# A change to a kernel

A Trainium2 kernel in raw Bass. Each change is traced through the code before it is run; then its result is given, and at the end why.

## The inputs

From the reference program:

~~~python
D_MODEL = 1024
BATCH = 1
SEQ = 256
DEPTH = 1
ATTN_HEADS = 8
ATTN_KV_HEADS = 2
ATTN_HEAD_DIM = 128
IDX_HEADS = 4
IDX_HEAD_DIM = 64
TOPK_MAX = 256
Q_BLOCK = 128
ROPE_THETA = 500000.0
ROPE_FRACTION = 4
SSD_EXPAND = 2
SSD_D_INNER = SSD_EXPAND * D_MODEL
SSD_HEAD_DIM = 64
SSD_HEADS = SSD_D_INNER // SSD_HEAD_DIM
SSD_GROUPS = 4
SSD_STATE = 128
SSD_CONV = 4
SSD_CHUNK = 128
SSD_CONV_CH = SSD_D_INNER + 2 * SSD_GROUPS * SSD_STATE
MEM_LEN = 256
MEM_HEADS = 4
MEM_HEAD_DIM = D_MODEL // MEM_HEADS
PEER_HEADS = 8
PEER_N_KEYS = 128
PEER_N_EXPERTS = PEER_N_KEYS * PEER_N_KEYS
PEER_KEY_DIM = 128
PEER_TOPK = 16
PEER_TOKEN_BLOCK = 128
N_BRANCHES = 2
EPS = 1e-6
IN_SPLIT_SIZES = (
    ATTN_HEADS * ATTN_HEAD_DIM,
    ATTN_KV_HEADS * ATTN_HEAD_DIM,
    ATTN_KV_HEADS * ATTN_HEAD_DIM,
    IDX_HEADS * IDX_HEAD_DIM,
    IDX_HEAD_DIM,
    IDX_HEADS,
    SSD_D_INNER,
    SSD_CONV_CH,
    SSD_HEADS,
    N_BRANCHES * D_MODEL,
)
GRID_W = 64
CTX_LEN = 256
def setup_inputs(seed=0):
    out = dict(first_inputs(seed))
    for name, value in second_inputs(seed + 1).items():
        if name != "x":
            out[name + "_2"] = value
    return out
def setup_inputs(seed=0):
    import zlib
    import numpy as np
    out = dict(_drawn_inputs(seed))
    spreads = {}
    factors = {'d_skip': 4.212,
     'ssd_norm_g': 3.249,
     'norm_cross_g': 7.531,
     'norm_mem_g': 6.914,
     'norm_ffn_g': 21.568,
     'norm_final_g': 7.733,
     'ctx_2': 47.303,
     'c_ctx_2': 30.348,
     'hg_norm_2': 11.442,
     'sgu_norm_g_2': 9.429,
     'sgu_norm_b_2': 50.197,
     'b_spatial_2': 10.561,
     'conv_b_2': 35.52,
     'norm_ffn_2': 5.251}
    for name, (base, spread) in spreads.items():
        noise = np.random.default_rng([zlib.crc32(name.encode()), seed]).standard_normal(out[name].shape)
        drawn = base * np.exp(spread * noise) if base else spread * noise
        out[name] = __import__('jax').numpy.asarray(drawn.astype(out[name].dtype))
    for name, factor in factors.items():
        out[name] = (out[name] * factor).astype(out[name].dtype)
    return out
~~~

## The kernel

This version passes the check below. Parts that the changes do not touch are left out, as marked.

~~~python
from contextlib import ExitStack
import itertools
import numpy as np
import concourse.bass as bass
from concourse import mybir
P = 128
T = 256
TT = T // P
D = 1024
KC = D // P
EPS = 1e-6
TWO_PI = [6.28125, float(np.float32(2 * np.pi - 6.28125) // 2**-20 * 2**-20), 0.0]
# ... lines 13 to 16 left out
QH, KVH, DH = 8, 2, 128
IH, IDH = 4, 64
TOPK = T // 4
SH, SP_, SG, SN = 32, 64, 4, 128
SD = SH * SP_
MH, MD = 4, 256
# ... lines 23 to 88 left out
E0 = {}
# ... lines 90 to 136 left out
class Banks:
    def __init__(self):
# ... lines 139 to 141 left out
        self.next = 0
    def job(self, *name, bank=None):
        b = self.next if bank is None else bank
        self.next = (b + 1) % 8
        self.fills[b] += 1
        self.at[name] = (b, self.fills[b])
    def loop(self, name, turns, width, banks=None):
# ... lines 149 to 151 left out
        for j in range(width):
            self.per[(name, j)] = used.count(used[j])
            self.fills[used[j]] += turns - 1
def plan_banks():
    B = Banks()
    B.start = {}
# ... lines 158 to 173 left out
    for t in range(TT):
        for r in range(2):
            B.job("idx", t, r)
    B.loop("gate", 2, 8)
    for t in range(TT):
# ... lines 179 to 184 stand in the diff
            for m in range(2):
                B.job("PTr", 0, m)
        if n == 6:
            for kv in range(KVH):
                B.job("oT", 0, kv)
# ... lines 190 to 201 left out
                B.job("xsTr", t, 0)
    groups = [(c, g) for c in range(TT) for g in range(SG)]
    turns = itertools.cycle((1, 2, 3, 4, 5, 6, 0))
    def turn(*name):
# ... lines 206 to 213 stand in the diff
                    turn("mT", t, h)
        if k in (0, 1, 2):
            for t in range(TT):
                turn("xsTr", t, k + 1)
# ... lines 218 to 221 left out
        if k >= 1:
            c, g = groups[k - 1]
            turn("yd", c, g)
# ... lines 225 to 360 left out
def bc(ap, axis, n):
    ap = ap.unsqueeze(axis)
    shape = list(ap.shape)
    shape[axis] = n
    return ap.to_broadcast(shape)
class Count:
    def __init__(self, sem):
        self.sem, self.n = sem, 0
    def by(self, ins, n=1):
        ins.then_inc(self.sem, n)
        self.n += n
        return self.n
class Chain:
    def __init__(self, eng, sem):
        self.eng, self.c = eng, Count(sem)
    def __call__(self, ins):
        self.eng.wait_ge(self.c.sem, self.c.by(ins))
def build(nc, A):
    B = plan_banks()
    with ExitStack() as ctx:
# ... lines 381 to 387 left out
        def sem(name):
            return ctx.enter_context(nc.semaphore(name))
        ps = ctx.enter_context(nc.psum_tensor("banks", [P, 8, 512], F32))
        bank_full = [sem(f"bank_full{b}") for b in range(8)]
        bank_free = [sem(f"bank_free{b}") for b in range(8)]
# ... lines 393 to 396 left out
        scratch = sb("scratch", [P, 2048])
# ... lines 398 to 428 left out
        h0 = sb("state_from_context", [P, 2, HH, P])
        mods = sb("modulation", [P, 48, 2])
        modsb = sb("modulation_sums", [P, 64])
        small = sb("small", [P, 1024])
        column_onehots = sb("column_onehots", [P, 2, 4, P])
# ... lines 434 to 439 stand in the diff
        h_in = [sem(f"units_loaded{s}") for s in range(4)]
        in_x = [sem(f"x_loaded{t}") for t in range(TT)]
        in_small = sem("rows_loaded")
        in_mem = sem("mem_loaded")
# ... lines 444 to 454 stand in the diff
            oc_ready gdiag x3_ready ffn_center ffn_gelu x4_ready out_ready act_step dve_step zeros_ready warm_zeros
            neg_a m_hi_ready m_lo_ready at_hi_ready at_lo_ready y_hi_ready y_lo_ready mg_hi_ready
            mg_lo_ready a2_hi_ready a2_lo_ready co_hi_ready plain_used y_seeded hi_begun a3_hi_ready
            a3_lo_ready x3_hi_ready x3_lo_ready hi_ready hi_used lo_ready ffn_lo_ready ffn_down_lo_ready
            x1_hi_ready x1_lo_ready x2_hi_ready x2_lo_ready cx_hi_ready cx_lo_ready rest_ready column_ready square_made
            slots_negated gated_made hidden_ready hidden_made summed""".split()
        S = {n: sem(n) for n in names}
        def C(name):
            o, w = CONST[name]
            return const[:, o:o + w]
# ... lines 465 to 467 left out
        def row(name):
# ... lines 469 to 496 left out
        def claim(name, turn=None):
            b, n = B.at[name]
            if turn is not None:
                nc.tensor.wait_ge(bank_free[b], turn * B.per[name] + (n - 1))
            elif n > 1:
                nc.tensor.wait_ge(bank_free[b], n - 1)
            return ps[:, b, :]
        def filled(ins, name):
            ins.then_inc(bank_full[B.at[name][0]], 1)
        def arrived(eng, name, turn=None):
            b, n = B.at[name]
            eng.wait_ge(bank_full[b], n if turn is None else turn * B.per[name] + n)
            return ps[:, b, :]
        def freed(eng, name, turn=None):
            b, n = B.at[name]
            eng.wait_ge(bank_free[b], n if turn is None else turn * B.per[name] + n)
        def free(ins, name):
            ins.then_inc(bank_free[B.at[name][0]], 1)
# ... lines 515 to 526 left out
        PT = area(28160, 2, 8, P)
        ROPE = area(32256, 2, TT, 24)
        ROPET = area(22016, 5, 96)
        RT = area(22656, 2, TT * 160)
        XS = area(18432, TT, 2048)
# ... lines 532 to 538 stand in the diff
        YT = area(4096, 16, T)
        MT = area(30208, KC, T)
        SQUARES = area(1024, D)
        MEMX = area(2048, TT, D)
        MKT = area(18432, KC, T)
# ... lines 544 to 581 left out
        SM = [area(28160, HH, P), small[:, 512:1024].rearrange("p (h n) -> p h n", h=HH)]
# ... lines 583 to 586 left out
        GSPAN = scratch[:, :].rearrange("p (d n) -> p d n", d=2)
# ... lines 588 to 592 left out
        FIN1 = small[:, 0:D]
# ... lines 594 to 598 left out
        WSP = small[:, 0:512].rearrange("p (h n) -> p h n", h=HH)
# ... lines 600 to 603 left out
        lo = lambda a, b: small[:, a:b]
# ... lines 605 to 607 left out
        ADT = lo(256, 320).rearrange("p (c h) -> p c h", c=TT)
        ACS = lo(320, 448).rearrange("p (c h) -> p c h", c=4)
# ... lines 610 to 636 left out
        hsl = lambda h: slice(h * P, (h + 1) * P)
        block = ctx.enter_context(nc.Block())
        @block.sync
        def _(sp):
# ... lines 641 to 673 left out
            for g in range(len(RING_TILES)):
# ... lines 675 to 677 left out
                if g == 1:
                    sp.dma_start(rows[:, :], A["rows"].partition_broadcast(P)).then_inc(in_small, 16)
                    sp.dma_start(small[:, 616:618].bitcast(I32), A["pos"]).then_inc(in_small, 16)
# ... lines 681 to 702 left out
        def _(pool):
            def split_rest(e, turn=None, n=8):
                i_ = 0 if turn is None else turn
                pool.wait_ge(S["hi_ready"], i_ * n + (e + 1))
                if e > 1:
                    pool.wait_ge(S["hi_begun"], i_ * n + e)
                nc.gpsimd.tensor_tensor(w_lo[:, e % 2, :], raw(e)[0], w_hi[:, e % 2, :],
                                        ALU.subtract).then_inc(S["rest_ready"], 1)
            pool.wait_ge(S["rest_ready"], 3)
            for e in range(3, 16):
                split_rest(e)
            pool.wait_ge(S["rest_ready"], 32)
# ... lines 715 to 725 stand in the diff
            for t in range(TT):
# ... lines 727 to 740 stand in the diff
            for t in range(TT):
                pool.dma_start(CX[:, t, :], A["ctx"][0, t * P:(t + 1) * P, :]).then_inc(in_ctx, 16)
            for e in range(E0["cross_q"], E0["cross_out"] + 1):
                split_rest(e)
            arrived(pool, ("co", MH - 1))
            pool.dma_start(KEYS, A["keys"]).then_inc(in_keys, 16)
            for e in range(E0["cross_out"] + 1, U0):
                split_rest(e)
            with pool.Fori(0, U_EARLY // 4) as i:
                for j in range(4):
                    split_rest(U0 + j, i, 4)
            for s in range(4):
                pool.wait_ge(h_out[s], 16 * P // 4)
            pool.dma_start(FIN1, A["fin1"].partition_broadcast(P)).then_inc(in_gain, 16)
            pool.wait_ge(S["p_ready"], P)
            pool.dma_start(R2, A["rows2"].partition_broadcast(P)).then_inc(in_second, 16)
# ... lines 757 to 761 left out
            pool.dma_start(FIN2, A["fin2"].partition_broadcast(P)).then_inc(in_second, 16)
            def split_down(r, turn=None):
# ... lines 764 to 767 left out
                nc.gpsimd.tensor_tensor(w_lo[:, e % 2, :], raw(e)[0], w_hi[:, e % 2, :],
                                        ALU.subtract).then_inc(S["ffn_down_lo_ready"], 1)
            def hidden_rest(value_job, c, par, turn=None):
                pool.wait_ge(S["hidden_made"], c + 1)
                freed(pool, value_job, turn)
                nc.gpsimd.tensor_tensor(hidden_lo[:, par, :], HF, hidden_hi[:, par, :],
                                        ALU.subtract).then_inc(S["hidden_ready"], 1)
# ... lines 775 to 782 left out
        def _(pe):
            def mm(out, lhsT, rhs, start=True, stop=True):
                return nc.tensor.matmul(out, lhsT, rhs, start=start, stop=stop, skip_group_check=True)
# ... lines 786 to 789 left out
            def transposes(job, pairs):
                b = claim(job)
                for k, src in enumerate(pairs):
                    ins = nc.tensor.transpose(b[:, k * P:(k + 1) * P], src, ident)
                filled(ins, job)
            def norm_transposes(name, src, n):
                for t in range(TT):
                    pe.wait_ge(S["xn_ready"], n * TT + t + 1)
                    for h in range(2):
                        transposes((name, t, h), [src[:, t, hsl(4 * h + k)] for k in range(4)])
# ... lines 800 to 835 left out
            def split_channels(e, job, hi, lo_, turn, n, rest_ready, rest_count, part=0, parts=1, half=None):
                b = claim(job, turn) if part == 0 else bank(job)
                at = KC * part
                def high(w):
                    for k in range(KC):
                        if half is not None and k % 4 == 0:
                            half(k // 4)
                        ins = mm(b[:, 0:T], w[:, hsl(k)], hi[:, at + k, :], start=(part == k == 0), stop=False)
                        if k == 0:
                            begun = ins
                        ins = mm(b[:, 0:T], w[:, hsl(k)], lo_[:, at + k, :], start=False, stop=False)
                    return begun, ins
                def rest(w):
                    for k in range(KC):
                        ins = mm(b[:, 0:T], w[:, hsl(k)], hi[:, at + k, :], start=False,
# ... lines 851 to 853 left out
                if part == parts - 1:
                    filled(ins, job)
# ... lines 856 to 858 left out
            for h in range(2):
                for t in range(TT):
                    pe.wait_ge(S["xn_ready"], t + 1)
                    transposes(("xT", t, h), [XN[:, t, hsl(4 * h + k)] for k in range(4)])
# ... lines 863 to 871 left out
            for t in range(TT):
                for h in range(2):
                    transposes(("qTr", t, h), [TOK[:, t, hsl(4 * h + k)] for k in range(4)])
# ... lines 875 to 878 left out
            b = claim(("ad0", "sums"))
            for c in range(2):
                for k in range(4):
                    ins = mm(b[:, 2 * k + c:2 * k + c + 1], ADS0[:, c, hsl(k)], C("ones")[:, 0:1])
            filled(ins, ("ad0", "sums"))
            for name in (("qTr", 1, 1), ("kTr",), ("iqTr",), ("ikTr",)):
                freed(pe, name)
            for t in range(TT):
                for r in range(2):
                    b = claim(("idx", t, r))
# ... lines 889 to 891 left out
                    filled(ins, ("idx", t, r))
# ... lines 893 to 896 left out
            for t in range(TT):
                w = P * (t + 1)
                for p in range(4):
                    b = claim(("lg", t, p))
# ... lines 901 to 903 left out
                    filled(ins, ("lg", t, p))
            pe.wait_ge(S["adt_ready"], 1)
            b = claim(("acs",))
            for c in range(TT):
                mm(b[:, c * 32:(c + 1) * 32], C("upto"), ADT[:, c, :])
# ... lines 909 to 914 stand in the diff
                for n in range(2 * (t + 1)):
                    transposes(("PTr", t, n), [LG[t][:, h, tsl(s)] for s, h in blocks[4 * n:4 * n + 4]])
            def attended(t):
                for kv in range(KVH):
                    b = claim(("oT", t, kv))
# ... lines 920 to 924 left out
                    filled(ins, ("oT", t, kv))
# ... lines 926 to 929 left out
            def keys_and_queries():
                pe.wait_ge(S["xbc_ready"], 8)
                transposes(("BTr",), [XBC[:, 16 + g, 0:P] for g in range(SG)])
                for c in range(TT):
                    b = claim(("cb", c))
                    for g in range(SG):
                        ins = mm(b[:, hsl(g)], XBC[:, 16 + g, tsl(c)], XBC[:, 20 + g, tsl(c)])
                    filled(ins, ("cb", c))
            for n in range(24):
                e = E0["in_xbc"] + n
# ... lines 940 to 952 left out
            def modulation_rows(q, j, parts=range(4)):
                b = claim((f"ad{q}", "rows", j)) if parts[0] == 0 else bank((f"ad{q}", "rows", j))
# ... lines 955 to 961 left out
                if parts[-1] == 3:
                    filled(ins, (f"ad{q}", "rows", j))
            def modulation_turned(q, j):
                freed(pe, (f"ad{q}", "rows", j))
                row2 = ADA_EARLY[j % 2] if q == 0 else ADA[:, j, :]
                b = claim((f"ad{q}", "turned", j))
                for k in range(4):
                    ins = mm(b[:, 2 * k:2 * k + 2], row2[:, hsl(k)], ident[0:2, 0:2])
                filled(ins, (f"ad{q}", "turned", j))
            def column_sums(job, last, accs):
                pe.wait_ge(S["summed"], SUMMED_COUNT[last])
                b = claim(job)
                for j, acc in enumerate(accs):
                    for k in range(4):
                        ins = mm(b[:, 2 * (4 * j + k):2 * (4 * j + k) + 2], acc[:, hsl(k)], C("ones")[:, 0:2])
                filled(ins, job)
# ... lines 978 to 991 stand in the diff
                    xs_turned(k + 1)
                if k in (4, 8):
                    modulation_turned(0, k // 4 - 1)
                if k < len(groups):
                    modulation_rows(0, k // 4, (k % 4,))
                if k >= 1:
                    c, g = groups[k - 1]
                    if c == 0:
                        pe.wait_ge(S["xdtd_ready"], g + 1)
                    if k == 1:
                        freed(pe, ("BTr",))
                    pe.wait_ge(S["m_ready"], k)
                    b = claim(("yd", c, g))
                    for j in range(8):
                        h = 8 * g + j
                        ins = mm(b[:, j * SP_:(j + 1) * SP_], EM[:, (k - 1) % 2, j, :],
                                 XS[:, c, h * SP_:(h + 1) * SP_])
                    filled(ins, ("yd", c, g))
                    if c == 0:
                        b = claim(("st", g))
                        filled(mm(b, BTOK[:, g, :], XDTD[:, g * 512:(g + 1) * 512]), ("st", g))
                    else:
                        freed(pe, ("st", g))
                        b = claim(("yo", g))
                        filled(mm(b, XBC[:, 20 + g, P:T], STATE[:, g, :]), ("yo", g))
# ... lines 1017 to 1020 left out
            for t in range(TT):
                pe.wait_ge(S["xn_ready"], 2 * TT + t + 1)
                for q in range(4):
                    transposes(("yTr", t, q), [YT_[:, t, hsl(4 * q + k)] for k in range(4)])
# ... lines 1025 to 1038 left out
            for h in range(2):
                for t in range(TT):
                    pe.wait_ge(S["xn_ready"], 3 * TT + t + 1)
                    transposes(("a2T", t, h), [XN[:, t, hsl(4 * h + k)] for k in range(4)])
            modulation_rows(0, 2, range(2, 4))
            for n in range(8):
                e = E0["cross_q"] + n
                split_channels(e, ("cq", n), a2_hi, a2_lo, None, 0, *rest_count(e),
                               half=(lambda h: both_ready("a2", 2 * h + 2)) if n == 0 else None)
                if n == 1:
                    modulation_turned(0, 2)
                if n == 6:
                    for h in range(2):
                        for t in range(TT):
                            pe.wait_ge(S["xn_ready"], 4 * TT + t + 1)
                            transposes(("cT", t, h), [XN[:, t, hsl(4 * h + k)] for k in range(4)])
# ... lines 1055 to 1348 left out
        def _(act):
            step = Chain(act, S["act_step"])
            def func(out, in_, f, **kw):
                return nc.scalar.activation(out, in_, f, **kw)
            def evacuate(job, out, turn=None, f=ACT.Copy, src=None, **kw):
                b = arrived(act, job, turn)
                free(func(out, b if src is None else src(b), f, **kw), job)
# ... lines 1356 to 1414 left out
            def evacuate_tok(b):
                for t in range(TT):
                    evacuate(("tok", b, t), TOK[:, t, b * 512:(b + 1) * 512])
# ... lines 1418 to 1424 left out
            def evacuate_z(b):
                for t in range(TT):
                    evacuate(("z", b, t), ZT[:, t, b * 512:(b + 1) * 512], f=ACT.Silu)
            def modulation_rows(q, j):
                evacuate((f"ad{q}", "rows", j), ADA_EARLY[j % 2] if q == 0 else ADA[:, j, :], src=lambda b: b[0:2, :])
            def modulation_turned(q, j):
                evacuate((f"ad{q}", "turned", j), mods[:, 16 * q + 4 * j:16 * q + 4 * j + 4, :],
                         src=lambda b: b[:, 0:8].rearrange("p (n c) -> p n c", c=2))
            def column_sums(job, first, count):
                evacuate(job, mods[:, first:first + count, :],
# ... lines 1435 to 1441 left out
            for t in range(TT):
                for h in range(2):
                    evacuate(("qTr", t, h), QT[:, 4 * h:4 * h + 4, tsl(t)], src=quarters)
            evacuate(("kTr",), KT.rearrange("p k t -> p (k t)"))
            evacuate(("iqTr",), IQT.rearrange("p k t -> p (k t)"))
            evacuate(("ikTr",), IKT, src=lambda b: b[:, 0:T])
            column_sums(("ad0", "sums"), 12, 4)
            act.wait_ge(S["dt_abs"], 1)
            func(NEGA, row("a_log"), ACT.Exp).then_inc(S["neg_a"], 1)
            step(func(DTS, DTS, ACT.Exp, scale=-1.0))
            func(DTL, DTS, ACT.Ln, bias=1.0).then_inc(S["dt_l"], 1)
            for t in range(TT):
                for r in range(2):
                    evacuate(("idx", t, r), RELU[:, 2 * t + r], f=ACT.Relu, scale=IDH ** -0.5, src=halves)
            with act.Fori(0, 2) as i:
                for j in range(8):
                    split_high(E0["in_gate"] + j + 2, i)
                    evacuate(("gate", j), GT[:, i * 8 + j, :], i, f=ACT.Sigmoid, src=lambda b: b[:, 0:T])
            def attention_exp(t):
                act.wait_ge(S["attn_masked"], t + 1)
                for h in range(QH):
                    ins = func(LG[t][:, h, :], LG[t][:, h, :], ACT.Exp, bias=smx[:, t, 1, h:h + 1],
                               scale=DH ** -0.5, accum_out=smx[:, t, 2, h:h + 1])
                ins.then_inc(S["attn_exp"], 1)
            x0 = E0["in_xbc"]
            split_high(x0 + 2)
            warm(ACT.Exp)
# ... lines 1469 to 1474 stand in the diff
            func(DTE, DTE, ACT.Exp).then_inc(S["acs_exp"], 1)
            split_high(x0 + 5)
            def probabilities(t):
                for n in range(2 * (t + 1)):
# ... lines 1479 to 1481 left out
                    evacuate(("PTr", t, n), PT[:, s, h:h + 4, :], src=quarters)
            def attended(t):
                for kv in range(KVH):
                    evacuate(("oT", t, kv), AT[kv][:, :, tsl(t)], src=quarters)
            for n in range(24):
# ... lines 1487 to 1499 left out
                if n == 9:
                    evacuate(("BTr",), BTOK.rearrange("p g n -> p (g n)"))
                if n == 13:
                    norm_squares(1, lambda t: MEMX[:, t, :], lambda t: SQUARES, lambda t: act.wait_ge(in_mem, 16 * TT))
                if n == 16:
# ... lines 1505 to 1513 stand in the diff
                    evacuate(("st", k - 1), STATE[:, k - 1, :])
                if k == 4:
                    modulation_turned(0, 0)
                if k in (3, 7):
# ... lines 1518 to 1520 left out
            def ssd_squares(t):
# ... lines 1522 to 1524 left out
                func(EM[:, :, :, :].rearrange("p u h l -> p (u h l)"), YT_[:, t, :], ACT.Square,
                     accum_out=stat[:, 0, 2, t:t + 1]).then_inc(S["norm_sq"], 1)
            for n in range(8):
                split_high(E0["mem_k"] + n + 2)
                evacuate(("mk", n), MKT[:, n, :], src=lambda b: b[:, 0:T])
# ... lines 1530 to 1533 left out
            for m in range(2, 10):
# ... lines 1535 to 1539 left out
                if m % 4 == 1:
                    for t in range(TT):
                        evacuate(("mv", m // 4 - 1, t), MV[:, t, (m // 4 - 1) * 512:(m // 4) * 512])
# ... lines 1543 to 1558 left out
            for n in range(8):
# ... lines 1560 to 1563 left out
                evacuate(("cq", n), CQT[:, n, :], src=lambda b: b[:, 0:T])
# ... lines 1565 to 1578 left out
            warm(ACT.Exp)
            for t in range(TT):
                act.wait_ge(S["cl_ready"], t + 1)
                for p in range(2):
                    b = arrived(act, ("cl", t, p))
                    for c in range(2):
                        h = 2 * p + c
                        ins = func(CL[t][:, h, :], b[:, c * T:(c + 1) * T], ACT.Exp, bias=smx[:, t, 1, h:h + 1],
                                   scale=MD ** -0.5, accum_out=smx[:, t, 2, h:h + 1])
# ... lines 1588 to 1614 left out
            for n in range(16):
# ... lines 1616 to 1622 left out
                if n in (3, 4):
                    act.wait_ge(S["ctx_e"], n - 2)
                    func(CLF[:, n - 3, :], CLF[:, n - 3, :], ACT.Ln, bias=1.0).then_inc(S["ctx_l"], 1)
                if n == 8:
                    act.wait_ge(S["ctx_nk"], 1)
                if n in (8, 9):
                    func(CKK[:, n - 8, :], CKK[:, n - 8, :], ACT.Exp, scale=-1.0).then_inc(S["ctx_k"], 1)
# ... lines 1630 to 1645 left out
            for t in range(TT):
                act.wait_ge(S["gate_sc"], t + 1)
                func(EAB[:, t, 2, :], EAB[:, t, 2, :], ACT.Exp).then_inc(S["gate_exp"], 1)
# ... lines 1649 to 1658 left out
            def columns(turn):
                for v in range(4):
                    ins = func(COLUMN[:, 0, v, :], C("iota"), ACT.Square,
                               bias=slots[:, 3, bass.ds(turn * 16 + v, 1)])
                ins.then_inc(S["square_made"], 1)
                act.wait_ge(S["square_made"], turn + 1)
                func(COLUMN[:, 0], COLUMN[:, 0], ACT.Relu, scale=-1.0, bias=1.0).then_inc(S["column_ready"], 1)
# ... lines 1666 to 1716 left out
            for m in range(2, N_IN2):
# ... lines 1718 to 1720 left out
                if m in (16, 18):
                    t = (m - 16) // 2
                    act.wait_ge(S["g_abs"], 1)
                    func(LF[:, t, :], LF[:, t, :], ACT.Exp, scale=-1.0).then_inc(S["g_e"], 1)
                if m in (19, 20):
                    act.wait_ge(S["g_e"], m - 18)
                    func(LF[:, m - 19, :], LF[:, m - 19, :], ACT.Ln, bias=1.0).then_inc(S["g_l"], 1)
                if m in (22, 23):
                    act.wait_ge(S["g_nk"], m - 21)
                    func(K2[:, m - 22, :], K2[:, m - 22, :], ACT.Exp, scale=-1.0).then_inc(S["g_k"], 1)
# ... lines 1731 to 1757 left out
            def row_root(n, t, added):
# ... lines 1759 to 1765 left out
                func(stat[:, 2, n, t:t + 1], stat[:, 3, n, t:t + 1], ACT.Sqrt, scale=1.0 / D,
                     bias=stat[:, 1, n, t:t + 1]).then_inc(S["norm_root"], 1)
# ... lines 1768 to 1785 left out
            def ffn_gate(job, c, par, turn=None):
                b = arrived(act, job, turn)[:, 0:T]
                func(CV[:, par, :], b, ACT.Identity, scale=col("taps")[:, bass.ds(c * 9 + 4, 1)],
                     bias=col("fconv_b")[:, bass.ds(c, 1)]).then_inc(S["ffn_center"], 1)
# ... lines 1790 to 1811 left out
        def _(dve):
            V = nc.vector
            step = Chain(dve, S["dve_step"])
            ts, tt, stt, cp = V.tensor_scalar, V.tensor_tensor, V.scalar_tensor_tensor, V.tensor_copy
# ... lines 1816 to 1842 left out
            def split_rest(e, ready, turn=None, n=8):
                i_ = 0 if turn is None else turn
                dve.wait_ge(S["hi_ready"], i_ * n + (e + 1))
                if e > 1:
                    dve.wait_ge(S["hi_begun"], i_ * n + e)
                tt(w_lo[:, e % 2, :], raw(e)[0], w_hi[:, e % 2, :], ALU.subtract).then_inc(S[ready], 1)
# ... lines 1849 to 1851 left out
            for h in range(2):
# ... lines 1853 to 1858 left out
                for t in range(TT):
                    dve.wait_ge(S["x1_hi_ready"], 2 * h + t + 1)
                    tt(x1_lo[:, k, tsl(t)], actT[:, k, tsl(t)], x1_hi[:, k, tsl(t)],
                       ALU.subtract).then_inc(S["x1_lo_ready"], 1)
# ... lines 1863 to 1865 left out
            def rest_quarters(hi, lo_, hi_ready, ready, src=None, per=2):
                for n in range(2 * per):
# ... lines 1868 to 1870 left out
                    tt(lo_[q], (actT if src is None else src)[q], hi[q], ALU.subtract).then_inc(S[ready], 1)
# ... lines 1872 to 1930 left out
            for t in range(TT):
                for a, b, hd, heads, f0 in ((0, 1280, DH, 10, 0), (1280, 1600, IDH, 5, 16)):
                    z_rests(*((2, 3), (4, 5))[t] if f0 == 0 else ((),(6,))[t])
                    half = hd // 8
# ... lines 1935 to 1953 left out
            dve.wait_ge(S["dt_l"], 1)
# ... lines 1955 to 1958 left out
            for t in range(TT):
# ... lines 1960 to 1973 left out
                step(ts(left, left, -OFF, OFF, ALU.mult, ALU.add))
            for t in range(TT):
                w = P * (t + 1)
                for p in range(4):
                    b = arrived(dve, ("lg", t, p)).rearrange("p (c n) -> p c n", c=2)
                    free(tt(LG[t][:, 2 * p:2 * p + 2, :], b[:, :, 0:w], bc(SC[:, 2 * t + 1, 0:w], 1, 2), ALU.add),
# ... lines 1980 to 1983 left out
                signal(ts(smx[:, t, 1, :], smx[:, t, 0, :], -(DH ** -0.5), None, ALU.mult), "attn_masked")
            def probabilities(t):
                dve.wait_ge(S["attn_exp"], t + 1)
                step(V.reciprocal(smx[:, t, 3, :], smx[:, t, 2, :]))
                signal(tt(LG[t], LG[t], bc(smx[:, t, 3, :], 2, P * (t + 1)), ALU.mult), "attn_prob")
            b = arrived(dve, ("acs",))
            free(cp(ACS, b[:, 0:128].rearrange("p (c h) -> p c h", c=4)), ("acs",))
            freed(dve, ("acs",))
            signal(tt(DTE, ACS[:, 2, :], ACS[:, 0, :], ALU.subtract), "acs_ready")
            def convolve(n):
                pair = [(("xbc", n + u), X_ORDER[n + u]) for u in range(2)]
                base = step.c.n
                for u, (job, c) in enumerate(pair):
                    ts(XBC[:, c, :], arrived(dve, job)[:, 0:T], col("conv_w")[:, 4 * c + 3:4 * c + 4],
                       col("conv_b")[:, c:c + 1], ALU.mult, ALU.add).then_inc(step.c.sem, 1)
                for m, k in enumerate((2, 1)):
                    for u, (job, c) in enumerate(pair):
                        o, b = XBC[:, c, :], bank(job)
                        dve.wait_ge(step.c.sem, base + 2 * m + u + 1)
                        stt(o[:, 3 - k:T], b[:, 0:T - 3 + k], col("conv_w")[:, 4 * c + k:4 * c + k + 1], o[:, 3 - k:T],
                            ALU.mult, ALU.add).then_inc(step.c.sem, 1)
                for u, (job, c) in enumerate(pair):
                    o, b = XBC[:, c, :], bank(job)
                    dve.wait_ge(step.c.sem, base + 4 + u + 1)
                    free(stt(o[:, 3:T], b[:, 0:T - 3], col("conv_w")[:, 4 * c:4 * c + 1], o[:, 3:T], ALU.mult, ALU.add),
                         job)
                step.c.n += 6
            def ssd_inputs(q):
                qs, heads = slice(512 * q, 512 * (q + 1)), slice(8 * q, 8 * q + 8)
                for t in range(TT):
                    b = by_head(arrived(dve, ("xsTr", t, q)))
                    tt(by_head(XS[:, t, qs]), b, bc(DT[:, t, heads], 2, SP_), ALU.mult)
                    free(tt(by_head(YT_[:, t, qs]), b, bc(row("d_skip")[:, heads], 2, SP_), ALU.mult), ("xsTr", t, q))
                for t in range(TT):
                    freed(dve, ("xsTr", t, q))
                if q == 0:
                    dve.wait_ge(S["acs_exp"], 1)
                signal(tt(by_head(XDTD[:, qs]), by_head(XS[:, 0, qs]), bc(DTE[:, heads], 2, SP_), ALU.mult), "xdtd_ready")
            def masked_products():
                for kv in range(KVH):
                    arrived(dve, ("oT", 1, kv))
                for c in range(TT):
                    b = arrived(dve, ("cb", c)).rearrange("p (g l) -> p g l", g=SG)
                    free(tt(CBM[:, c], b, bc(C("upto"), 1, SG), ALU.mult), ("cb", c))
# ... lines 2028 to 2032 left out
            for n in range(4, 24, 2):
                convolve(n)
                if n == 14:
                    masked_products()
                if n == 16:
                    row_means(1, D)
                    ssd_inputs(0)
# ... lines 2040 to 2054 stand in the diff
                signal(tt(EM[:, k % 2], EM[:, k % 2], bc(CBM[:, c, g, :], 1, 8), ALU.mult), "m_ready")
            def group_sums(k):
                c, g = k // SG, k % SG
                gs = slice(g * 512, (g + 1) * 512)
                if c == 0:
                    b = arrived(dve, ("yd", c, g))
                    free(tt(YT_[:, 0, gs], YT_[:, 0, gs], b, ALU.add), ("yd", c, g))
                else:
                    b = arrived(dve, ("yo", g))
                    free(tt(by_head(XDTD[:, gs]), by_head(b), bc(EAC[:, 1, 8 * g:8 * g + 8], 2, SP_), ALU.mult),
# ... lines 2065 to 2067 left out
                    b = arrived(dve, ("yd", c, g))
                    free(tt(YT_[:, 1, gs], YT_[:, 1, gs], b, ALU.add), ("yd", c, g))
            def group_gated(g, t):
                gs = slice(g * 512, (g + 1) * 512)
                freed(dve, ("yd", t, g))
                ins = tt(YT_[:, t, gs], YT_[:, t, gs], ZT[:, t, gs], ALU.mult)
# ... lines 2074 to 2081 stand in the diff
                    group_sums(k - 2)
                if k < n_groups:
                    masked_decay(k)
                if k < 3:
                    ssd_inputs(k + 1)
# ... lines 2087 to 2091 left out
                if 4 <= k < n_groups:
# ... lines 2093 to 2096 left out
            group_sums(n_groups - 1)
# ... lines 2098 to 2100 left out
            for kv in range(KVH):
                dve.wait_ge(S["at_hi_ready"], kv + 1)
                half = slice(4 * kv, 4 * kv + 4)
                tt(at_lo[:, half, :], AT[kv], at_hi[:, half, :], ALU.subtract).then_inc(S["at_lo_ready"], 1)
            rest_quarters(y_hi, y_lo, "y_hi_ready", "y_lo_ready", YT, 4)
            def merged_rest(n):
                dve.wait_ge(S["mg_hi_ready"], n + 1)
                tt(mg_lo[:, n, :], MG[:, n, :], mg_hi[:, n, :], ALU.subtract).then_inc(S["mg_lo_ready"], 1)
# ... lines 2109 to 2111 left out
            split_rest(m0, "lo_ready")
            for n in range(8):
                part = area(28672 + T * (n % 2), T)
                split_rest(m0 + 3 * n + 1, "lo_ready")
                add_scaled("ada1", 4 * (n % 2) + n // 2, ADS1[:, n % 2, :])
                free(tt(part, GT[:, n, :], arrived(dve, ("ma", n))[:, 0:T], ALU.mult), ("ma", n))
                split_rest(m0 + 3 * n + 2, "lo_ready")
                split_rest(m0 + 3 * n + 3, "lo_ready")
                free(tt(MG[:, n, :], GT[:, 8 + n, :], arrived(dve, ("ms", n))[:, 0:T], ALU.mult), ("ms", n))
# ... lines 2121 to 2126 left out
            for e in range(E0["w_out"] + 1, E0["cross_q"]):
                split_rest(e, "lo_ready")
            def add_residual(name):
                for b in range(2):
                    for t in range(TT):
                        h = hres[:, t, b * 512:(b + 1) * 512]
                        free(tt(h, h, arrived(dve, (name, b, t)), ALU.add), (name, b, t))
# ... lines 2134 to 2138 left out
            for h in range(2):
                k = slice(4 * h, 4 * h + 4)
                for t in range(TT):
                    b = arrived(dve, ("a2T", t, h)).rearrange("p (k n) -> p k n", k=4)
                    free(tt(actT[:, k, tsl(t)], b, bc(col("g_cross")[:, k], 2, P), ALU.mult), ("a2T", t, h))
                for t in range(TT):
                    dve.wait_ge(S["a2_hi_ready"], 2 * h + t + 1)
                    tt(a2_lo[:, k, tsl(t)], actT[:, k, tsl(t)], a2_hi[:, k, tsl(t)],
                       ALU.subtract).then_inc(S["a2_lo_ready"], 1)
# ... lines 2148 to 2163 left out
            for h in range(2):
                for t in range(TT):
                    dve.wait_ge(S["cx_hi_ready"], 2 * h + t + 1)
                    q = (slice(None), slice(4 * h, 4 * h + 4), tsl(t))
                    tt(cx_lo[q], CXT[q], cx_hi[q], ALU.subtract).then_inc(S["cx_lo_ready"], 1)
# ... lines 2169 to 2261 left out
            ts(slots[:, 3, :], slots[:, 1, :], -1.0, None, ALU.mult).then_inc(S["slots_negated"], 1)
            with dve.Fori(0, T // 16) as i:
                for u in range(4):
# ... lines 2265 to 2272 left out
                    if u:
                        quad = bc(slots[:, 1, bass.ds(i * 16 + 4 * u, 4)], 2, P)
                        tt(COLUMN[:, u % 2], bc(C("iota"), 1, 4), quad, ALU.is_equal).then_inc(S["dve_columns"], 1)
# ... lines 2276 to 2280 left out
            def gate_row(a, turn=None):
# ... lines 2282 to 2290 left out
                tt(gated_lo[:, s, :], GATED[:, s, :], gated_hi[:, s, :], ALU.subtract).then_inc(S["p_ready"], 1)
# ... lines 2292 to 2456 left out
            def x3_features(t):
# ... lines 2458 to 2464 left out
                for h in range(2):
                    dve.wait_ge(S["x3_hi_ready"], 2 * t + h + 1)
                    q = (slice(None), slice(4 * h, 4 * h + 4), tsl(t))
                    tt(x3_lo[q], actT[q], x3_hi[q], ALU.subtract).then_inc(S["x3_lo_ready"], 1)
# ... lines 2469 to 2483 left out
            def conv_channels(gate_job, c, base, par, turn=None):
# ... lines 2485 to 2487 left out
                for n, k in enumerate((0, 1, 2, 3, 5, 6, 7, 8)):
# ... lines 2489 to 2491 left out
                    if n:
                        dve.wait_ge(step.c.sem, base + n)
                    ins = stt(o[:, ro, wo], x[:, ri, wi], tap(k), o[:, ro, wo], ALU.mult, ALU.add)
                    if k < 8:
                        ins.then_inc(step.c.sem, 1)
# ... lines 2497 to 2630 left out
~~~

## The check

Each version is built for the chip and then run in the instruction-level simulator with its race detector on. The run must end, and the outputs must be finite and agree with the reference within bounds. A version can fail by a data race, a semaphore race, a deadlock, NaN or inf, wrong values, a read of memory that it has not written, or a refusal by the build. The simulator fills memory that was never written with NaN and refuses most reads of bytes that still belong to an earlier tile.

## Change 1, to the kernel above

~~~diff
--- before.py
+++ after.py
@@ -179,6 +179,8 @@
         for p in range(4):
             B.job("lg", t, p)
     B.job("acs")
+    B.job("acr")
+    B.next = (B.next - 1) % 8
     for n in range(24):
         B.job("xbc", n)
         if n == 5:
@@ -206,8 +208,8 @@
         B.job(*name, bank=next(turns))
     for k in range(len(groups) + 1):
         if k < len(groups):
-            turn("row", *groups[k], 0)
-            turn("row", *groups[k], 1)
+            next(turns)
+            next(turns)
         if k == 0:
             for t in range(TT):
                 for h in range(2):
@@ -434,6 +436,7 @@
         gated_hi = over("gated_high", "column_onehots", 0, [P, 4, T])
         gated_lo = over("gated_rest", "scratch", 0, [P, 4, T])
         spill = nc.dram_tensor("unit_spill", [P, P, T], F32).ap()
+        decay_rows = nc.dram_tensor("decay_rows", [TT * SG, 8 * P], F32).ap()
         ring_loaded = [sem(f"ring_loaded{s}") for s in range(RING)]
         ffn_loaded = [sem(f"ffn_loaded{s}") for s in range(FRING)]
         h_out = [sem(f"units_stored{s}") for s in range(4)]
@@ -444,11 +447,13 @@
         in_const = sem("const_loaded")
         in_ctx = sem("ctx_loaded")
         in_keys = sem("subkeys_loaded")
+        rows_out = sem("decay_rows_stored")
+        rows_in = [sem(f"decay_rows_loaded{b}") for b in range(2)]
         in_gain = sem("first_gain_loaded")
         in_second = sem("second_consts_loaded")
         out_done = sem("out_stored")
         names = """norm_sq norm_ms norm_root xn_ready act_ready rope_ready xbc_ready attn_masked attn_exp
-            attn_prob dt_abs dt_l adt_ready acs_ready acs_exp seg_exp m_ready adtb_ready xdtd_ready
+            attn_prob dt_abs dt_l adt_ready acs_ready acs_exp seg_exp m_ready decays_made xdtd_ready
             y_ready mem_v merged_ready cl_ready cprob gate_sc gate_exp idx_ready onehot_ready
             p_ready silu_c ctx_abs ctx_l ctx_nk ctx_f ctx_k ctx_kd rope_arg rope_sin g_abs g_e g_l g_nk g_logf
             g_k g_kd g_H z_made dve_columns ctx_e o_ms o_root v_ms v_root rows_used v_ready
@@ -532,7 +537,8 @@
         YT_ = area(22528, TT, 2048)
         BTOK = area(0, SG, P)
         EM = area(26624, 2, 8, P)
-        ADTB = scratch[:, :].rearrange("p (b h l) -> p b h l", b=2, h=8)
+        DROW = scratch[:, :].rearrange("p (b h l) -> p b h l", b=2, h=8)
+        ACR = small[0:32, 640:896].rearrange("p (c l) -> p c l", c=TT)
         CBM = area(28672, TT, SG, P)
         XDTD = area(4096, 2048)
         STATE = area(6144, SG, 512)
@@ -715,11 +721,11 @@
             with pool.Fori(0, 2) as i:
                 for e in range(8):
                     split_rest(e + 32, i)
-            def adt_rows(k):
-                c, g = k // SG, k % SG
+            def load_decay_rows(k):
                 if k > 1:
-                    arrived(pool, ("row", (k - 2) // SG, (k - 2) % SG, 1))
-                nc.gpsimd.tensor_copy(ADTB[:, k % 2], bc(ADT[:, c, 8 * g:8 * g + 8], 2, P)).then_inc(S["adtb_ready"], 1)
+                    pool.wait_ge(S["decays_made"], k - 1)
+                pool.dma_start(DROW[:, k % 2].rearrange("p h l -> p (h l)"),
+                               decay_rows[k].partition_broadcast(P)).then_inc(rows_in[k % 2], 16)
             for n in range(12):
                 split_rest(E0["in_xbc"] + n)
             arrived(pool, ("oT", 1, 1))
@@ -727,14 +733,20 @@
                 pool.dma_start(MEMX[:, t, :], A["mem"][0, t * P:(t + 1) * P, :]).then_inc(in_mem, 16)
             for n in range(12, 18):
                 split_rest(E0["in_xbc"] + n)
-            pool.wait_ge(S["adt_ready"], 1)
-            adt_rows(0)
-            for n in range(18, 24):
+            freed(pool, ("acr",))
+            for c in range(TT):
+                pool.dma_start(decay_rows[c * SG:(c + 1) * SG].rearrange("g (h l) -> (g h) l", h=8),
+                               ACR[:, c, :]).then_inc(rows_out, 16)
+            for n in range(18, 21):
                 split_rest(E0["in_xbc"] + n)
-            adt_rows(1)
+            pool.wait_ge(rows_out, 16 * TT)
+            load_decay_rows(0)
+            load_decay_rows(1)
+            for n in range(21, 24):
+                split_rest(E0["in_xbc"] + n)
             split_rest(E0["mem_k"])
             for k in range(2, TT * SG):
-                adt_rows(k)
+                load_decay_rows(k)
             for e in range(E0["mem_k"] + 1, E0["merge"]):
                 split_rest(e)
             pool.wait_ge(S["merged_ready"], 8)
@@ -909,6 +921,10 @@
             for c in range(TT):
                 ins = mm(b[:, 64 + c * 32:64 + (c + 1) * 32], C("ones"), ADT[:, c, :])
             filled(ins, ("acs",))
+            b = claim(("acr",))
+            for c in range(TT):
+                ins = mm(b[0:32, c * P:(c + 1) * P], ADT[:, c, :], C("upto"))
+            filled(ins, ("acr",))
             def probabilities_turned(t):
                 pe.wait_ge(S["attn_prob"], t + 1)
                 blocks = [(s, h) for s in range(t + 1) for h in range(QH)]
@@ -978,14 +994,6 @@
             pe.wait_ge(S["silu_c"], 1)
             groups = [(c, g) for c in range(TT) for g in range(SG)]
             for k in range(len(groups) + 1):
-                if k < len(groups):
-                    c, g = groups[k]
-                    pe.wait_ge(S["adtb_ready"], k + 1)
-                    for half in range(2):
-                        b = claim(("row", c, g, half))
-                        for j in range(4):
-                            ins = mm(b[:, hsl(j)], ADTB[:, k % 2, 4 * half + j, :], C("upto"))
-                        filled(ins, ("row", c, g, half))
                 if k == 0:
                     norm_transposes("mT", MEMX, 1)
                 if k in (0, 1, 2):
@@ -1469,6 +1477,7 @@
             attention_exp(0)
             split_high(x0 + 3)
             split_high(x0 + 4)
+            evacuate(("acr",), ACR.rearrange("p c l -> p (c l)"), src=lambda b: b[0:32, 0:T])
             attention_exp(1)
             act.wait_ge(S["acs_ready"], 1)
             step(func(EAC.rearrange("p c h -> p (c h)"), lo(320, 384), ACT.Exp))
@@ -1505,9 +1514,16 @@
                     norm_root(1)
             warm(ACT.Exp)
             for k in range(TT * SG):
-                for half in range(2):
-                    freed(act, ("row", k // SG, k % SG, half))
-                func(EM[:, k % 2], EM[:, k % 2], ACT.Exp).then_inc(S["seg_exp"], 1)
+                c, g = k // SG, k % SG
+                act.wait_ge(rows_in[k % 2], 16 * (k // 2 + 1))
+                if k > 1:
+                    arrived(act, ("yd", (k - 2) // SG, (k - 2) % SG))
+                for j in range(8):
+                    ins = func(EM[:, k % 2, j, :], DROW[:, k % 2, j, :], ACT.Relu, scale=-1.0,
+                               bias=ACS[:, c, 8 * g + j:8 * g + j + 1])
+                ins.then_inc(S["decays_made"], 1)
+                act.wait_ge(S["decays_made"], k + 1)
+                func(EM[:, k % 2], EM[:, k % 2], ACT.Exp, scale=-1.0).then_inc(S["seg_exp"], 1)
                 if k == 0:
                     high_quarters("mT", m_hi, lambda n: freed(act, ("mT", n // 2, n % 2)), "m_hi_ready", MT)
                 if 1 <= k <= SG:
@@ -2040,15 +2056,6 @@
                 if n == 18:
                     scale_by_roots(1, lambda t: MEMX[:, t, :], lambda t: MEMX[:, t, :])
             n_groups = TT * SG
-            def decay_rows(k):
-                c, g = k // SG, k % SG
-                for half in range(2):
-                    b = arrived(dve, ("row", c, g, half))
-                    for j in range(4):
-                        h = 8 * g + 4 * half + j
-                        ins = ts(EM[:, k % 2, 4 * half + j, :], b[:, hsl(j)], ACS[:, c, h:h + 1], 0.0,
-                                 ALU.subtract, ALU.min)
-                    free(ins, ("row", c, g, half))
             def masked_decay(k):
                 c, g = k // SG, k % SG
                 dve.wait_ge(S["seg_exp"], k + 1)
@@ -2074,8 +2081,6 @@
                 if g == SG - 1:
                     signal(ins, "y_ready")
             for k in range(n_groups + 1):
-                if k < n_groups:
-                    decay_rows(k)
                 if k == 0:
                     features("mT", MT, col("g_mem"))
                 if k >= 2:
~~~

### Trace

1. The hunks in order.
 - Plan, line 179: a new job "acr" after "acs", then `B.next` is stepped back by one.
 - Plan, turns: the "row" jobs go, replaced by two bare `next(turns)`.
 - Allocations: DRAM `decay_rows` [8, 1024].
 - Semaphores: `rows_out`, `rows_in[0..1]`; `adtb_ready` becomes `decays_made`.
 - Views: `ADTB` becomes `DROW` over scratch; `ACR` = `small[0:32, 640:896]`.
 - Pool: `adt_rows` becomes `load_decay_rows`, a broadcast DMA; the store of `ACR` is new, and the place of the row work among the `split_rest` calls changes.
 - PE: two matmuls fill "acr"; the "row" matmuls go.
 - ACT: evacuates "acr" after `split_high(x0 + 4)`; builds EM with Relu, then Exp.
 - DVE: `decay_rows` and its call go.

2. Bank of "acr". `job` takes `b = self.next`, sets `self.next = (b + 1) % 8` and adds a fill. Let "acs" sit on bank a. "acr" takes a+1 as fill n, leaving `next` at a+2. `B.next = (B.next - 1) % 8` returns it to a+1. The next printed job is `B.job("xbc", n)` with n = 0, so xbc 0 sits on bank a+1 as fill n+1. The eight "lg" jobs precede "acs", so "acs" reuses the bank of lg(0,0) and "acr" that of lg(0,1). The claim of "acr" waits for lg(0,1)'s free on DVE, which needs nothing new. That claim closes.

3. Claim of xbc 0. `claim` does `nc.tensor.wait_ge(bank_free[b], n - 1)` with the job's own fill, so xbc 0 waits until `bank_free[a+1]` is n. The n-th free there is that of "acr", made by `evacuate(("acr",), ...)` on ACT. In `split_channels` the claim is the first statement, `b = claim(job, turn) if part == 0 else bank(job)`, ahead of `high` and `rest`. No matmul of unit x0 is therefore issued before ACT has evacuated "acr".

4. What does ACT run before that evacuation? In program order: the gate loop, `split_high(x0 + 2)`, `warm(ACT.Exp)`, `attention_exp(0)`, `split_high(x0 + 3)`, `split_high(x0 + 4)`, then `evacuate(("acr",), ...)`. Does any of these depend on xbc 0?
 The high halves live in two slots: Pool reads `w_hi[:, e % 2, :]`. The gate loop calls `split_high(E0["in_gate"] + j + 2, i)` for j 0..7, i 0..1. Pool's `split_rest(e + 32, i)` numbers gate units 32..47, and its `E0["in_xbc"]` units follow, so x0 = 48. The loop's last trip, j = 7, i = 1, splits 32 + 9 + 8 = 49 = x0 + 1. On leaving it the slots hold x0 and x0+1, neither yet used by PE.
 `split_high(x0 + 2)` writes unit 50 into slot 0, which holds unit 48, the stationary operand of xbc 0's `high` matmuls.

5. Does `split_high` wait for PE? Its body is among the left-out lines; the names include `hi_used`. The two slots settle it without the body. In the version that passes with the race detector, the write of unit 50 over unit 48 must be ordered after xbc 0's matmuls read it. Between the gate loop's last evacuation and `split_high(x0 + 2)` ACT has no other printed instruction. A gate evacuation cannot supply the order, since PE issues xbc 0 after the gate units, "lg" and "acs". So the wait is inside `split_high`, for PE having used unit e-2.

6. The cycle with numbers. PE, after filling "acr", reaches the claim of xbc 0 and waits for `bank_free[a+1]` = n. ACT stands at `split_high(x0 + 2)`, waiting for PE's use of unit 48, which is in xbc 0. The free of "acr" comes three splits later on the same in-order ACT stream. Even were the first split passed, `split_high(x0 + 4)` would need xbc 2 used. Neither engine can advance.

7. Could another free reach the count on bank a+1? Later frees of that bank belong to xbc 0 or later fills, which follow the same claim. Could PE reach xbc 0 before "acr"? The new matmuls stand directly after `filled(ins, ("acs",))`, ahead of `for n in range(24)`. Before the change, xbc 0 on a+1 waited only for lg(0,1), freed by DVE, so no such cycle existed. The suspicion stands.

8. "acr" arithmetic and legality. `ADT[:, c, :]` is [128, 32] and `C("upto")` [128, 128], giving [32, 128] at columns 128c of one bank. Each is a single start matmul on disjoint columns, and the Trainium skill's PSUM page says `first_mm` clears bits and not data, so both results remain. ACT reads `b[0:32, 0:T]` into ACR, 256 columns on 32 partitions. Legal.

9. DRAM path. Pool does `freed(pool, ("acr",))` before its stores. Each stores 32 rows of 128 into four rows of 1024, so row 8g+j lands at group g, head j. `pool.wait_ge(rows_out, 16 * TT)` waits for the full 32 before any load, which is the completion rule of the Trainium skill's DMA page. Closed.

10. DROW reuse. Load k on slot k % 2 waits for `decays_made` ≥ k-1, meaning Relu step k-2 is complete. For k = 2 that is 1; for k = 7 it is 6. ACT waits `rows_in[k % 2]` for 16(k//2 + 1): k = 0 gives 16, k = 3 gives 32, k = 7 gives 64. Two loads on one semaphore are never in flight together, since load k follows ACT's wait for load k-2. Closed.

11. EM. Relu gives max(ACS_s - row_l, 0), and Exp with scale -1 gives exp(min(row_l - ACS_s, 0)), the value of the removed subtract and min. For k > 1 ACT waits for "yd" of k-2, whose matmuls read that slot; they follow `m_ready`, so DVE's multiply is done too. Exp waits `decays_made` ≥ k+1. `acs_ready` was awaited earlier on ACT, which covers ACS. Closed.

12. Removed waits. `adtb_ready` has no printed user left. The bare `next(turns)` calls keep the other turn jobs on their former banks, with fill counts computed from the plan. The other tenants of small columns 640:896 are partly left out; `pos` at 616:618 does not meet them.

13. Weighing. The data path of the change holds in steps 8 to 11. The fault is the placement of ACT's evacuation behind weight splits that need xbc 0, while xbc 0 needs the bank the evacuation frees. It is met on every schedule, well before the decay loop. The only unseen element is the body of `split_high`, whose wait follows from the two slots. The forecast is a deadlock between PE and ACT at the claim of xbc 0.

Verdict before the run: it deadlocks (chance of passing: 4 in 100).

### Result

The version deadlocked.

~~~text
DeadlockException: Deadlock detected!
simulate(): machine quiescent with 18 timeline(s) still parked — deadlock:
  core 0 I-10705: parked on SemWait { wait: SyncWait { sync_type: semaphore, id: 101, ant_name: Some("bank_full1"), wait_mode: sem_ge_imm, wait_value: Some(9), wait_reg: None }, receive_overhead_ns: 7 }
  core 0 I-1920: parked on SemWait { wait: SyncWait { sync_type: semaphore, id: 227, ant_name: Some("hi_begun"), wait_mode: sem_ge_imm, wait_value: Some(49), wait_reg: None }, receive_overhead_ns: 35 }
  core 0 I-195: parked on SemWait { wait: SyncWait { sync_type: semaphore, id: 243, ant_name: Some("rest_ready"), wait_mode: sem_ge_imm, wait_value: Some(50), wait_reg: None }, receive_overhead_ns: 0 }
[cut]
~~~

## Trying a fix

Step 6 found this cycle. `hi_begun` 49 needs unit 48, xbc 0, begun; `rest_ready` 50 needs the rest of unit 49, behind that wait. `bank_full1` 9 is likely a consumer's wait for a fill PE never makes. The message names no engines and is cut.

~~~diff
--- before.py
+++ after.py
@@ -1473,4 +1473,5 @@
                 ins.then_inc(S["attn_exp"], 1)
             x0 = E0["in_xbc"]
+            evacuate(("acr",), ACR.rearrange("p c l -> p (c l)"), src=lambda b: b[0:32, 0:T])
             split_high(x0 + 2)
             warm(ACT.Exp)
@@ -1478,5 +1479,4 @@
             split_high(x0 + 3)
             split_high(x0 + 4)
-            evacuate(("acr",), ACR.rearrange("p c l -> p (c l)"), src=lambda b: b[0:32, 0:T])
             attention_exp(1)
             act.wait_ge(S["acs_ready"], 1)
~~~

PE fills "acr" after the gate units, "lg" and "acs", none of which needs a later ACT instruction in the printed code. ACT can therefore free its bank before `split_high(x0 + 2)` waits on xbc 0. No fill or bank changes. The risks are an unprinted tenant of small columns 640:896, still live at the earlier write, and a later fault in the decay loop over `DROW` or `EM` that the deadlock hid. Passing is more likely than not. Chance of passing: 70 in 100.

The patched version passed the check.

The patched version passes, so the early evacuation ends the deadlock and the forecast's two risks, a tenant of columns 640:896 and a fault in the decay loop, did not show; it was not run on a chip. The patch cures the fault and keeps the whole change. What it leaves is a link: xbc 0 still waits for ACT's free of "acr". By step 5 `split_high(x0 + 2)` already followed xbc 0, so little order is added.

## Why change 1 failed

The rule comes from the code's in-order streams and its bank counts: a bank's next job must not be, or come on PE before, work that the bank's evacuation needs. Before the change, xbc 0 reused the bank of lg(0, 1), which DVE frees without any xbc unit. The chip would hang too (not run): the cycle is in the semaphores, and the Trainium skill's PSUM page gives ScalarE a strict FIFO queue.

The trace in hindsight. Steps 2 to 4 and 6 hold and decided it: xbc 0 on the bank of "acr", its free behind three splits. Step 5 inferred the wait inside `split_high`, whose body is left out; the result fits it but does not print ACT's wait. Step 13 is too strong in calling that body the only unseen element: PE's calls for the xbc units, in lines 940 to 952, are left out too, and step 3 takes them to be `split_channels`. That x0 is 48 rested on Pool's numbering, and the result agrees. Steps 8 to 11 cleared the data path; the patched version keeps those lines apart from the place of the evacuation, so the simulator's pass supports them. No second fault was named, and none showed.

To carry over. When a new PSUM job is put into a bank rotation, find the next job on its bank and check that the engine which frees the new job does not, earlier in its own order, wait, directly or through another engine, for that next job or for anything after it on PE.
